# A change to a kernel

A Trainium2 kernel in raw Bass. Each change is traced through the code before it is run; then its result is given, and at the end why.

## The inputs

From the reference program:

~~~python
D_MODEL = 1024
BATCH = 1
SEQ = 2048
DEPTH = 1
DEC_BATCH = 8
DEC_SEQ = 4
PAST_LEN = 8192
PAGE_SIZE = 128
HEAD_DIM = 64
D_SB = D_MODEL // 2
H_SB = D_SB // HEAD_DIM
CH_MLP = 128
D_MLP = D_MODEL - D_SB
G_MLP = D_MLP // CH_MLP
D_MIX = D_SB + D_MLP
D_IN = 3 * D_SB + 2 * D_MLP
CHUNK = 128
Q_BLOCK = 128
D_FF = 2816
CONV_W = 3
N_MOD = 6
SB_BIAS_INIT = -8.0
EPS = 1e-6
kernel_name = 'hymba_style_stickbreak_gmlp_convffn_step'
_drawn_inputs = setup_inputs
def setup_inputs(seed: int = 0) -> dict:
    key = jax.random.key(seed)
    ks = jax.random.split(key, 24)
    n_pages = PAST_LEN // PAGE_SIZE
    n_used = DEC_BATCH * n_pages
    n_pool = n_used + (n_used + 3) // 4
    nrm = jax.random.normal
    f32 = jnp.float32
    return {
        'x_prompt': nrm(ks[0], (BATCH, SEQ, D_MODEL), f32),
        'x_sample': nrm(ks[1], (DEC_BATCH, DEC_SEQ, D_MODEL), f32),
        'c_prompt': nrm(ks[2], (BATCH, D_MODEL), f32),
        'c_sample': nrm(ks[3], (DEC_BATCH, D_MODEL), f32),
        'cache_k': nrm(ks[4], (DEPTH, n_pool, PAGE_SIZE, H_SB, HEAD_DIM), f32),
        'cache_v': nrm(ks[5], (DEPTH, n_pool, PAGE_SIZE, H_SB, HEAD_DIM), f32),
        'state_conv': nrm(ks[6], (DEPTH, DEC_BATCH, CONV_W - 1, 2 * D_FF), f32),
        'page_table': jax.random.permutation(ks[7], n_pool)[:n_used].reshape(DEC_BATCH, n_pages).astype(jnp.int32),
        'norm1_g': 1.0 + 0.02 * nrm(ks[8], (DEPTH, D_MODEL), f32),
        'norm2_g': 1.0 + 0.02 * nrm(ks[9], (DEPTH, D_MODEL), f32),
        'w_ada': 0.5 * D_MODEL ** -0.5 * nrm(ks[10], (DEPTH, D_MODEL, N_MOD * D_MODEL), f32),
        'b_ada': 0.02 * nrm(ks[11], (DEPTH, N_MOD * D_MODEL), f32),
        'w_in': D_MODEL ** -0.5 * nrm(ks[12], (DEPTH, D_MODEL, D_IN), f32),
        'q_norm_g': 1.0 + 0.02 * nrm(ks[13], (DEPTH, HEAD_DIM), f32),
        'k_norm_g': 1.0 + 0.02 * nrm(ks[14], (DEPTH, HEAD_DIM), f32),
        'sb_bias': SB_BIAS_INIT + 0.5 * nrm(ks[23], (DEPTH, H_SB), f32),
        'v_norm_g': 1.0 + 0.02 * nrm(ks[15], (DEPTH, G_MLP, CH_MLP), f32),
        'w_s': CHUNK ** -0.5 * nrm(ks[16], (DEPTH, G_MLP, CHUNK, CHUNK), f32),
        'b_s': 1.0 + 0.1 * nrm(ks[17], (DEPTH, G_MLP, CHUNK), f32),
        'w_out': D_MIX ** -0.5 * nrm(ks[18], (DEPTH, D_MIX, D_MODEL), f32),
        'w_up': D_MODEL ** -0.5 * nrm(ks[19], (DEPTH, D_MODEL, 2 * D_FF), f32),
        'conv_w': CONV_W ** -0.5 * nrm(ks[20], (DEPTH, CONV_W, 2 * D_FF), f32),
        'conv_b': 0.02 * nrm(ks[21], (DEPTH, 2 * D_FF), f32),
        'w_down': D_FF ** -0.5 * nrm(ks[22], (DEPTH, D_FF, D_MODEL), f32),
    }
def setup_inputs(seed=0):
    import zlib
    import numpy as np
    out = dict(_drawn_inputs(seed))
    spreads = {}
    factors = {'cache_k': 8.0,
     'cache_v': 8.0,
     'norm1_g': 2.974,
     'norm2_g': 8.318,
     'q_norm_g': 8.0,
     'k_norm_g': 7.886,
     'sb_bias': 4.58,
     'v_norm_g': 8.252,
     'b_s': 3.68,
     'conv_b': 8.0}
    for name, (base, spread) in spreads.items():
        noise = np.random.default_rng([zlib.crc32(name.encode()), seed]).standard_normal(out[name].shape)
        drawn = base * np.exp(spread * noise) if base else spread * noise
        out[name] = __import__('jax').numpy.asarray(drawn.astype(out[name].dtype))
    for name, factor in factors.items():
        out[name] = (out[name] * factor).astype(out[name].dtype)
    return out
~~~

## The kernel

This version passes the check below. Parts that the changes do not touch are left out, as marked.

~~~python
import concourse.bass as bass
from concourse import mybir
from contextlib import ExitStack
F32 = mybir.dt.float32
BF16 = mybir.dt.bfloat16
I32 = mybir.dt.int32
ALU = mybir.AluOpType
ACT = mybir.ActivationFunctionType
AX = mybir.AxisListType
P = 128
D = 1024
KT = D // P
SEQ = 2048
NSEQ, TS = 8, 4
S = NSEQ * TS
H, HD = 8, 64
DSB = H * HD
HP = H // 2
G = 4
# ... lines 20 to 23 left out
CT = 512
# ... lines 25 to 29 left out
IN_COLUMNS = {"u": 3 * DSB, "g": 4 * DSB, "q": 0, "k": DSB, "v": 2 * DSB}
def next_inputs(nc, sem, ctx):
    return {"w": ctx.enter_context(nc.sbuf_tensor("in_w", [P, KT, DIN], F32)),
            "hT": ctx.enter_context(nc.sbuf_tensor("in_hT", [P, 2, KT, 2 * P], F32)),
            "hs": ctx.enter_context(nc.sbuf_tensor("in_hs", [P, KT, S], F32)),
            "w_loaded": {kind: sem("in_w_loaded_" + kind) for kind in IN_COLUMNS},
            "sq": ctx.enter_context(nc.sbuf_tensor("in_sq", [P, 2 * DSB], F32)), "rs": ctx.enter_context(nc.sbuf_tensor("in_rs", [P, 2 * P], F32)),
            "x_loaded": [sem(f"in_x_loaded{t}") for t in range(2)], "xs_loaded": sem("in_xs_loaded")}
def load_in_weights(sp, a, nxt, kind):
    col = IN_COLUMNS[kind]
    src = a["w_in"][0].rearrange("(t p) n -> p t n", p=P)[:, :, col:col + DSB]
    sp.dma_start(nxt["w"][:, :, col:col + DSB], src).then_inc(nxt["w_loaded"][kind], 16)
def rows(ap):
    return ap.rearrange("(r p) -> r p", p=P)
def prepare(nc, sem, a, k, nxt):
    with ExitStack() as ctx:
        def sb(name, shape, dt=F32):
            return ctx.enter_context(nc.sbuf_tensor(name, shape, dt))
# ... lines 48 to 70 left out
        def _(sp):
# ... lines 72 to 74 left out
            sp.dma_start(nxt["hT"][:, 0, :, :], x_cols[:, :, 0:2 * P]).then_inc(nxt["x_loaded"][0], 16)
            for kt in range(KT):
                if kt >= 2:
                    sp.wait_ge(mod_part, kt - 1)
                src = a["w_ada"][0].rearrange("(t p) n -> t p n", p=P)[kt]
                sp.dma_start(wada[:, kt % 2, :], src).then_inc(wada_loaded[kt % 2], 16)
            load_in_weights(sp, a, nxt, "u")
            sp.dma_start(nxt["hs"][:], x_cols[:, :, SEQ:SEQ + S]).then_inc(nxt["xs_loaded"], 16)
            sp.dma_start(nxt["hT"][:, 1, :, :], x_cols[:, :, 2 * P:4 * P]).then_inc(nxt["x_loaded"][1], 16)
        @block.gpsimd
        def _(pool):
# ... lines 86 to 105 left out
            pool.affine_select(out=wsT[:], in_=wsT[:], compare_op=ALU.is_ge, fill=0.0, base=0,
                               pattern=[[0, G], [1, P]], channel_multiplier=-1).then_inc(ws_masked, 2)
        @block.scalar
        def _(act):
# ... lines 110 to 121 left out
            for half in range(2):
                if half:
                    act.wait_ge(x_summed, 1)
                src = x0[:, KT // 2 * half:KT // 2 * half + KT // 2, :].rearrange("p t q -> p (t q)")
                act.activation(sq[:], src, ACT.Square).then_inc(x_squared, 1)
# ... lines 127 to 149 left out
        def _(pe):
# ... lines 151 to 171 left out
            for kt in range(KT):
                pe.wait_ge(wada_loaded[kt % 2], 16 * (kt // 2) + 16)
# ... lines 174 to 185 left out
        def _(dve):
# ... lines 187 to 205 left out
            for b, bank in enumerate((pT[:, 0, :], pT[:, 1, :], pT2[:])):
# ... lines 207 to 209 left out
                dve.tensor_tensor(acc[:, rows16, :].rearrange("p (q s) c -> p q s c", q=4),
                                  bank.rearrange("p (s q c) -> p q s c", s=4, q=4)[:, :, :, 0:9], bias, ALU.add).then_inc(mod_added, 1)
            dve.wait_ge(mod_added, 3)
            for w in range(2):
                gain = vecT[:, 48 + 8 * w:56 + 8 * w].unsqueeze(2).to_broadcast([P, KT, 9])
                scale = acc[:, 24 * w + 8:24 * w + 16, :]
                dve.scalar_tensor_tensor(k["gain"][:, w, :, :], scale, 1.0, gain, ALU.add, ALU.mult)
def constants(nc, ctx):
    def sb(name, shape, dt=F32):
        return ctx.enter_context(nc.sbuf_tensor("k_" + name, shape, dt))
    return {
        "ident": sb("ident", [P, P]), "ident_b": sb("ident_b", [P, P], BF16),
        "mask": sb("mask", [P, P], BF16), "mask_s": sb("mask_s", [TS, P]),
        "gain": sb("gain", [P, 2, KT, 9]), "mod": sb("mod", [P, 48, 9]), "ones": sb("ones", [P, P]),
        "vecT": sb("vecT", [P, 240]),
        "bias": sb("bias", [P, 2, H]), "bias_s": sb("bias_s", [P, 2]), "pt": sb("pt", [1, NSEQ * NPAGE], I32),
        "eps": sb("eps", [P, 1]),
    }
def input_constants(nc, ctx):
    def sb(name, shape, dt=F32):
        return ctx.enter_context(nc.sbuf_tensor("k_" + name, shape, dt))
    return {"wsT": sb("wsT", [P, G, P]), "wd": sb("wd", [S, G, S]), "qg": sb("qg", [P, 1]), "kg": sb("kg", [P, HD]),
            "vg": sb("vg", [P, G, P]), "bs": sb("bs", [P, G]), "bs_s": sb("bs_s", [2 * S, G])}
IN_KINDS = "ugqkv"
NPAIR = SEQ // (2 * P)
SAMPLE = -1
def in_events():
    events = [("modulate", 0), ("sums", 0), ("tdiff", "u")]
    groups = list(range(NPAIR - 1)) + [SAMPLE, NPAIR - 1]
    before, late = None, ([], [], [])
# ... lines 240 to 247 stand in the diff
            late = [("mix", p), ("om", p)], [("turn", p, "q"), ("copy", p, "q")], [("turn", p, "om"), ("copy", p, "om")]
            before = p
            continue
        if before != SAMPLE:
            late = turn_k, [], []
        else:
# ... lines 254 to 260 stand in the diff
                   m("g", 7), m("g", 3), *ahead(("stat", 0))]
        events += [m("q", 1), m("g", 4), ("gelu", p, "g"), *ahead(("nsq", 1), ("fold", 1)), m("q", 2), *once(("tdiff", "k")), m("q", 6), m("q", 5), *ahead(("stat", 1)),
                   ("square", p, "g"), ("reduce", p, "g"), m("q", 7), ("hroot", p, "g"), *ahead(("root",)), m("q", 3), ("hnorm", p, "g"),
# ... lines 264 to 273 stand in the diff
        seen[event[0]] = seen.get(event[0], 0) + 1
        at[event] = seen[event[0]]
    return at
IN_EVENTS = in_events()
IN_AT = ordinals(IN_EVENTS)
IN_PRODUCTS = [event[1:] for event in IN_EVENTS if event[0] == "mul"]
IN_UNITS = list(dict.fromkeys((p, kind) for p, kind, part in IN_PRODUCTS))
# ... lines 281 to 287 stand in the diff
    for item in items:
        of[item] = last.get(place(item))
        last[place(item)] = item
    return of
IN_EARLIER = last_users(IN_PRODUCTS, lambda product: in_bank(*product))
SAMPLE_ROW = {"g": 0, "u": 32, "q": 64, "v": 96, "k": 0}
TURNS_OF = [event[1:] + (t,) if event[0] == "turn" else (event[1], "mix", t) for event in IN_EVENTS if event[0] in ("turn", "mix")
            for t in range(1 if event[1] == SAMPLE else 2)]
TURN_AT = {turn: n + 1 for n, turn in enumerate(TURNS_OF)}
def turn_bank(turn):
    p, use, t = turn
# ... lines 299 to 304 stand in the diff
    at = GROUP_ORDER.index(p)
    return GROUP_ORDER[at - 1] if at else None
def project_in(nc, sem, a, k, nxt, dr, out):
    with ExitStack() as ctx:
        def sb(name, shape, dt=F32):
# ... lines 310 to 321 stand in the diff
        prod_done, taken, added = sem("in_product_done"), sem("in_product_taken"), sem("in_product_added")
        squared, folded, statted, rooted, inverted = (sem("in_" + n) for n in ("x_squared", "x_folded", "x_summed", "x_rooted", "x_inverted"))
        scaled, h_ready, hs_ready = sem("in_x_scaled"), sem("in_h_ready"), sem("in_h_sample_ready")
        sums_ready, diffs_ready = sem("in_sums_ready"), sem("in_diffs_ready")
        sq_ready, hss_ready, hroot_ready, hrstd_ready, normed = (sem("in_" + n) for n in ("sq_ready", "hss_ready", "hroot_ready", "hrstd_ready", "normed"))
        gelued, gained, om_ready = sem("in_gelu_done"), sem("in_gained"), sem("in_om_ready")
        turn_done, copied = sem("in_turn_done"), sem("in_turn_copied")
        stored = {use: sem("in_stored_" + use) for use in ("q", "k", "om", "kn", "v", "gv")}
        def tile_of(p, kind, t):
            return raw["v"][rows_at(p, kind), 1, :] if (p, kind) == (SAMPLE, "u") else raw[kind][rows_at(p, kind), t, :]
        def rows_at(p, kind):
            return slice(SAMPLE_ROW[kind], SAMPLE_ROW[kind] + S) if p == SAMPLE else slice(0, P)
        def size(p):
            return S if p == SAMPLE else P
        def tiles(p):
            return 1 if p == SAMPLE else 2
        def nth(name, *which):
            return IN_AT[(name, *which)]
        def prod(product):
            return IN_PRODUCTS.index(product) + 1
        def drained(eng, product):
            if product in IN_ADDED:
                eng.wait_ge(added, IN_ADDED.index(product) + 1)
            else:
                eng.wait_ge(taken, IN_TAKEN.index(product) + 1)
        def stores(p):
            return 16 * (GROUP_ORDER.index(p) + 1)
# ... lines 349 to 359 left out
        def om_count(p, t):
            return sum(tiles(q) for q in GROUP_ORDER[:GROUP_ORDER.index(p)]) + t + 1
        def reduced_before(event):
            return sum(1 for e in IN_EVENTS[:IN_EVENTS.index(event)] if e[0] == "reduce")
        def roots_before(p):
            return nth("root", p) - 1
        def done_scaling(eng, p):
            earlier = [e[1] for e in IN_EVENTS[:IN_EVENTS.index(("root", p))] if e[0] == "root"]
            if earlier and earlier[-1] == SAMPLE:
                eng.wait_ge(hs_ready, 1)
            elif earlier:
                eng.wait_ge(scaled, 2 * earlier[-1])
        block = ctx.enter_context(nc.Block())
        @block.sync
        def _(sp):
            def load_x(p):
                src = a["x_cols"].rearrange("(t p) q -> p t q", p=P)[:, :, 2 * P * p:2 * P * p + 2 * P]
                sp.dma_start(hT[:, p % 2, :, :], src).then_inc(x_loaded[p % 2], 16)
            def cols_of(p):
                return slice(SEQ, SEQ + S) if p == SAMPLE else slice(2 * P * p, 2 * P * p + 2 * P)
            def rows_of(o, p):
                if p == SAMPLE:
                    return out[o + "_s"][0].rearrange("b s h e -> (b s) (h e)")
                return out[o + "_p"][0, 0].rearrange("(n p) h e -> p n (h e)", p=P)[:, 2 * p:2 * p + 2, :]
            def store_rows(o, use, p, tile):
                src = tile[rows_at(p, o), 0, :] if p == SAMPLE else tile[:]
                sp.dma_start(rows_of(o, p), src).then_inc(stored[use], 16)
# ... lines 387 to 405 stand in the diff
                    store_rows("k", "kn", which[0], raw["k"])
                if name == "gain" and which[1] == "g" and which[0] == SAMPLE:
                    sp.wait_ge(gained, IN_AT[event])
                    sp.dma_start(out["gv_s"][0].rearrange("b s g c -> (b s) (g c)"), raw["g"][0:S, 0, :]).then_inc(stored["gv"], 16)
                if name == "copy":
                    store_cols(which[1], which[0])
            for use in ("q", "k", "om", "kn", "v"):
                sp.wait_ge(stored[use], stores(NPAIR - 1))
            sp.wait_ge(stored["gv"], 16)
        @block.tensor
        def _(pe):
            def multiply(p, kind, part):
                product = (p, kind, part)
                R, bank = size(p), pB[in_bank(*product)]
# ... lines 420 to 426 stand in the diff
                    many = "guqv" if kind == "g" else "k"
                    left = [(0, kt) for kt in range(KT)]
                    right = [(1, kt) for kt in range(halfk)] + [(0, kt) for kt in range(halfk)] + [(1, kt) for kt in range(halfk, KT)]
                    for n, (half, kt) in enumerate(left + right):
# ... lines 431 to 438 stand in the diff
                    return
                A11, A12, A21, A22 = tokens_of(p)
# ... lines 441 to 454 stand in the diff
                left, right = {1: (A11, B11), 2: (A12, B21), 6: (S2, T2), 5: (S1, B12), 7: (S3, T3), 3: (S4, B22), 4: (A22, T4)}[part]
                for kt in range(halfk):
                    last = pe.matmul(bank[:, 0:HC], left[:, kt, :], right[:, kt, :], start=kt == 0 and part in (1, 2, 5), stop=kt == halfk - 1,
                                     skip_group_check=part in (6, 7, 4, 3))
                last.then_inc(prod_done, 1)
            def turn_waits(turn):
                earlier = TURN_EARLIER[turn]
                if earlier:
                    if earlier[1] == "mix":
                        pe.wait_ge(om_ready, om_count(earlier[0], earlier[2]))
                    else:
                        pe.wait_ge(copied, COPY_AT[earlier])
            for event in IN_EVENTS:
                name, *which = event
                if name == "mul":
                    multiply(*which)
                elif name == "stat":
# ... lines 472 to 474 left out
                    if p == SAMPLE:
                        pe.wait_ge(squared, nth("nsq", p, half))
                        for kt in range(KT):
                            last = pe.matmul(pS[:, 0:S], k["ones"][:], sq[:, kt * S:kt * S + S], start=kt == 0, stop=kt == KT - 1)
# ... lines 479 to 482 left out
                elif name == "mix":
                    p, R = which[0], size(which[0])
                    pe.wait_ge(gained, nth("gain", p, "g"))
# ... lines 486 to 492 left out
                elif name == "turn":
                    p, use = which
                    R = size(p)
                    if use == "om":
                        pe.wait_ge(om_ready, om_count(p, tiles(p) - 1))
                    elif use == "q":
                        pe.wait_ge(normed, nth("hnorm", p, "q"))
                    else:
                        pe.wait_ge(gained, nth("gain", p, "k"))
                    for t in range(tiles(p)):
                        turn_waits((p, use, t))
                        kind = "u" if use == "om" else use
                        at = rows_at(p, kind)
                        for r in range(HP):
                            last = pe.transpose(pX[turn_bank((p, use, t))][:, r * R:(r + 1) * R], tile_of(p, kind, t)[:, r * P:(r + 1) * P], k["ident"][at, at])
                        last.then_inc(turn_done, 1)
        @block.scalar
        def _(act):
            def free_raw(p, kind):
                earlier = group_before(p)
                if earlier is None:
                    return
                last = tiles(earlier) - 1
                if kind == "u" and p != SAMPLE:
                    before = NPAIR - 2 if earlier == SAMPLE else earlier
                    act.wait_ge(turn_done, TURN_AT[before, "om", tiles(before) - 1])
                if kind == "g":
                    act.wait_ge(turn_done, TURN_AT[earlier, "mix", last])
                    if earlier == SAMPLE:
                        act.wait_ge(stored["gv"], 16)
                if kind == "q":
                    act.wait_ge(turn_done, TURN_AT[earlier, "q", last])
                if kind == "k":
                    act.wait_ge(turn_done, TURN_AT[earlier, "k", last])
                    act.wait_ge(stored["kn"], stores(earlier))
                if kind == "v":
                    act.wait_ge(stored["v"], stores(earlier))
                    if earlier == SAMPLE:
# ... lines 531 to 537 stand in the diff
                if part == "s":
                    for one in "vguq" if kind == "g" else "k":
                        free_raw(p, one)
                        at = rows_at(p, one)
# ... lines 542 to 553 stand in the diff
                return raw[kind][:]
            def complete(p, kind):
                if p == SAMPLE:
                    drained(act, (p, "k" if kind == "k" else "g", "s"))
                else:
                    for part in (7, 3, 4):
                        drained(act, (p, kind, part))
            for event in IN_EVENTS:
                name, *which = event
                if name == "mul" and tuple(which) in IN_TAKEN:
                    take(*which)
                elif name == "nsq":
                    p, half = which
                    if IN_AT[event] > 1:
                        act.wait_ge(statted, IN_AT[event] - 1)
                    if reduced_before(event):
                        act.wait_ge(hss_ready, reduced_before(event))
                    if p == SAMPLE:
                        act.wait_ge(xs_loaded, 16)
                        act.activation(sq[:, 0:KT * S], hs[:].rearrange("p t q -> p (t q)"), ACT.Square).then_inc(squared, 1)
                    else:
                        act.wait_ge(x_loaded[p % 2], 16 * (p // 2) + 16)
                        src = hT[:, p % 2, halfk * half:halfk * half + halfk, :].rearrange("p t q -> p (t q)")
                        act.activation(sq[:], src, ACT.Square).then_inc(squared, 1)
                elif name == "root":
                    p = which[0]
                    n = S if p == SAMPLE else 2 * P
                    act.wait_ge(statted, max(IN_AT[e] for e in IN_EVENTS if e[:2] == ("stat", p)))
                    done_scaling(act, p)
                    act.activation(rs[:, 0:n], pS[:, 0:n], ACT.Sqrt, scale=1.0 / D, bias=k["eps"][:]).then_inc(rooted, 1)
                elif name == "modulate":
# ... lines 585 to 587 left out
                    for kt in range(KT):
                        tile = hT[:, p % 2, kt, :]
                        act.activation(tile, tile, ACT.Identity, scale=k["gain"][:, 0, kt, 0:1], bias=k["mod"][:, kt, 0:1]).then_inc(h_ready, 1)
                elif name == "gelu":
# ... lines 592 to 594 left out
                elif name == "square":
                    p, kind = which
                    if kind == "g":
                        act.wait_ge(gelued, nth("gelu", p, "g"))
                    else:
                        complete(p, kind)
                    act.wait_ge(statted, sum(1 for e in IN_EVENTS[:IN_EVENTS.index(event)] if e[0] == "stat"))
                    if reduced_before(event):
                        act.wait_ge(hss_ready, reduced_before(event))
                    dst = sq[rows_at(p, kind), 0:tiles(p) * DSB].rearrange("p (n e) -> p n e", e=DSB)
                    act.activation(dst, whole(p, kind), ACT.Square).then_inc(sq_ready, 1)
                elif name == "hroot":
                    p, kind = which
                    n, per = tiles(p) * (G if kind == "g" else H), P if kind == "g" else HD
                    act.wait_ge(hss_ready, statistics(p, kind))
                    if statistics(p, kind) > 1:
                        act.wait_ge(hrstd_ready, statistics(p, kind) - 1)
                    at = rows_at(p, kind)
                    act.activation(hroot[at, 0:n], hss[at, 0:n], ACT.Sqrt, scale=1.0 / per, bias=k["eps"][at, :]).then_inc(hroot_ready, 1)
# ... lines 614 to 627 stand in the diff
                        into = dst[:, :, t * R:(t + 1) * R]
                        if use == "q":
                            act.activation(into, src, ACT.Identity, scale=k["qg"][:, 0:1]).then_inc(copied, 1)
                        else:
                            act.activation(into, src, ACT.Copy).then_inc(copied, 1)
        @block.vector
        def _(dve):
            def add(p, kind, part):
                product = (p, kind, part)
                t, half, ahead = {2: (0, 0, 1), 7: (1, 1, 5), 3: (0, 1, 6)}[part]
                dve.wait_ge(prod_done, prod(product))
                drained(dve, (p, kind, ahead))
                dst = raw[kind][:, t, HC * half:HC * half + HC]
                dve.tensor_tensor(dst, dst, pB[in_bank(*product)][:, 0:HC], ALU.add).then_inc(added, 1)
            for event in IN_EVENTS:
                name, *which = event
                if name == "mul" and tuple(which) in IN_ADDED:
                    add(*which)
                elif name == "tdiff":
                    kind, n = which[0], 4 * IN_KINDS.index(which[0])
                    B11, B12, B21, B22 = weights_of(kind)
                    T2, T3, T4 = (tw[kind][:, i, :, :] for i in range(3))
                    dve.wait_ge(w_loaded[kind], 16)
                    for i, (into, one, two) in enumerate(((T3, B22, B12), (B12, B12, B11), (T2, B22, B12), (T4, B21, T2))):
                        if i:
                            dve.wait_ge(diffs_ready, n + i)
                        dve.tensor_tensor(into, one, two, ALU.subtract).then_inc(diffs_ready, 1)
                elif name == "invert":
# ... lines 656 to 659 left out
                    if p == SAMPLE:
                        dve.wait_ge(inverted, IN_AT[event])
# ... lines 662 to 666 left out
                elif name == "reduce":
                    p, kind = which
                    R, n, e = size(p), tiles(p) * (G if kind == "g" else H), P if kind == "g" else HD
                    dve.wait_ge(sq_ready, IN_AT[event])
                    if IN_AT[event] > 1:
                        dve.wait_ge(hroot_ready, IN_AT[event] - 1)
                    at = rows_at(p, kind)
                    dve.reduce_sum(hss[at, 0:n], sq[at, 0:n * e].rearrange("p (h e) -> p h e", e=e), axis=AX.X).then_inc(hss_ready, 1)
                elif name == "hnorm":
# ... lines 676 to 682 left out
                    dve.reciprocal(hrstd[at, 0:n], hroot[at, 0:n]).then_inc(hrstd_ready, 1)
# ... lines 684 to 686 left out
                elif name == "om":
                    p, R = which[0], size(which[0])
                    bs = k["bs_s"] if p == SAMPLE else k["bs"]
                    dve.wait_ge(gelued, nth("gelu", p, "u"))
                    for t in range(tiles(p)):
                        dve.wait_ge(turn_done, TURN_AT[p, "mix", t])
                        for g in range(G):
# ... lines 694 to 698 left out
        def _(pool):
            for event in IN_EVENTS:
                name, *which = event
                if name == "fold":
                    pool.wait_ge(squared, nth("nsq", *which))
                    pool.tensor_tensor(sq[:, 0:4 * P], sq[:, 0:4 * P], sq[:, 4 * P:8 * P], ALU.add).then_inc(folded, 1)
                    pool.wait_ge(folded, 2 * IN_AT[event] - 1)
                    pool.tensor_tensor(sq[:, 0:2 * P], sq[:, 0:2 * P], sq[:, 2 * P:4 * P], ALU.add).then_inc(folded, 1)
                elif name == "scale":
                    p = which[0]
                    pool.wait_ge(inverted, IN_AT["invert", p])
                    for half in range(2):
                        tile = hT[:, p % 2, halfk * half:halfk * half + halfk, :]
                        pool.tensor_tensor(tile, tile, rs[:].unsqueeze(1).to_broadcast([P, halfk, 2 * P]), ALU.mult).then_inc(scaled, 1)
                elif name == "sums":
                    p = which[0]
                    A11, A12, A21, A22 = tokens_of(p)
# ... lines 716 to 727 stand in the diff
                    R = size(p)
                    pool.wait_ge(normed, statistics(p, kind))
                    if kind == "k":
                        tile = raw["k"][0:R, 0:tiles(p), :].rearrange("p n (h e) -> p (n h) e", e=HD)
                        by = k["kg"][0:R, :].unsqueeze(1).to_broadcast([R, tiles(p) * H, HD])
                    else:
                        tile = raw["g"][0:R, 0:tiles(p), :]
                        by = k["vg"][0:R].rearrange("p g c -> p (g c)").unsqueeze(1).to_broadcast([R, tiles(p), DSB])
                    pool.tensor_tensor(tile, tile, by, ALU.mult).then_inc(gained, 1)
KC = 512
NQ = SEQ // P
LAG = 3
RS = 6
PAIRS = 2
LEFT_ROWS = 4
def attention_plan():
    steps, n = [], 0
# ... lines 745 to 752 left out
def attend_prompt(nc, sem, a, k, dr, out, sa):
# ... lines 754 to 763 left out
        at = row_end(n) - (i + 1) * P
# ... lines 765 to 769 left out
    with ExitStack() as ctx:
        def sb(name, shape, dt=F32):
            return ctx.enter_context(nc.sbuf_tensor("at_" + name, shape, dt))
        q = sb("q", [P, PAIRS, SEQ])
        kT, v = sb("kT", [P, PAIRS, SEQ]), sb("v", [P, PAIRS, NQ, P])
# ... lines 775 to 779 left out
        pZ = ctx.enter_context(nc.psum_tensor("at_pZ", [P, 2, 2, KC], F32))
# ... lines 781 to 784 left out
        first_loaded, k_loaded, q_loaded, v_loaded = ([sem(f"at_{n}_loaded{p}") for p in range(PAIRS)] for n in ("first", "k", "q", "v"))
# ... lines 786 to 791 left out
        def _(sp):
            def load(h, p, inputs=False):
                pair = lambda t: dr[t][0:DSB, 0:SEQ].rearrange("(r p) q -> r p q", p=P)[bass.ds(h, 1), :, :]
                part = lambda t, lo, hi: pair(t)[:, :, lo:hi].rearrange("r p q -> p (r q)")
                sp.dma_start(q[:, p, SEQ - P:SEQ], part("qT", SEQ - P, SEQ)).then_inc(first_loaded[p], 16)
                sp.dma_start(kT[:, p, SEQ - KC:SEQ], part("kT", SEQ - KC, SEQ)).then_inc(first_loaded[p], 16)
                if inputs:
                    sa.sp_inputs(sp)
                sp.dma_start(kT[:, p, 0:SEQ - KC], part("kT", 0, SEQ - KC)).then_inc(k_loaded[p], 16)
                sp.dma_start(q[:, p, 0:SEQ - P], part("qT", 0, SEQ - P)).then_inc(q_loaded[p], 16)
                src = out["v_p"][0, 0].rearrange("(n p) h e -> p n (h e)", p=P)[:, :, bass.ds(h * P, P)]
                sp.dma_start(v[:, p, :, :], src).then_inc(v_loaded[p], 16)
            def store(it, p):
                sp.wait_ge(o_copied, NROW * it + NQ * (p + 1) + 2)
                dst = dr["catT"][0:DSB, 0:SEQ].rearrange("(r p) q -> r p q", p=P)[bass.ds(PAIRS * it + p, 1), :, :]
                sp.dma_start(dst.rearrange("r p q -> p (r q)"), oT[:, p, :]).then_inc(oT_stored[p], 16)
# ... lines 808 to 868 left out
        def _(act):
# ... lines 870 to 872 left out
            with act.Fori(0, TURNS) as it:
                for s in range(NS + LAG + 1):
# ... lines 875 to 887 left out
                    if 0 <= s - LAG < NS:
# ... lines 889 to 891 left out
                        act.activation(wT[:, t % 2, 1, c:KC], pW[:, 1, c:KC], ACT.Copy).then_inc(wT_read[1], 1)
                    if 0 <= s - LAG - 1:
                        t = s - LAG - 1
                        p, n, i, lo, hi = steps[t]
                        if lo == 0:
# ... lines 897 to 899 left out
                            act.activation(oT[:, p, i * P:(i + 1) * P], pO[:, 0:P], ACT.Copy).then_inc(o_copied, 1)
        @block.vector
        def _(dve):
# ... lines 903 to 910 left out
            with dve.Fori(0, TURNS) as it:
                dve.wait_ge(stop_ready, NS * it + 2)
                dve.tensor_scalar(bias[:], k["bias"][:, :, bass.ds(2 * PAIRS * it, 2 * PAIRS)], 1.0, None, ALU.mult).then_inc(bias_ready, 1)
                for s in range(NS + LAG):
# ... lines 915 to 919 left out
                    if s < NS:
# ... lines 921 to 925 left out
                        for e in range(2):
                            first = 1.0 if first_key(s) else left[:, e, x1:x1 + 1]
# ... lines 928 to 941 left out
SG = NSEQ // 2
# ... lines 943 to 948 left out
class SampleAttention:
# ... lines 950 to 958 left out
        self.sums = self.vpage[:, 0, 0:2, :]
# ... lines 960 to 972 left out
    def sp_inputs(self, sp):
        cols = lambda t: self.dr[t][0:DSB, SEQ:SEQ + S].rearrange("(r p) q -> p r q", p=P)
        sp.dma_start(self.qraw[:], cols("qT")).then_inc(self.in_loaded, 16)
        sp.dma_start(self.knew[:], cols("kT")).then_inc(self.in_loaded, 16)
        sp.dma_start(self.vnew[:], self.out["v_s"][0].rearrange("b s h e -> s b (h e)")).then_inc(self.in_loaded, 16)
    def sp_pages(self, sp, N, of_keys, j):
        m, g = N // 2, N % 2
        table = "cache_k" if of_keys else "cache_v"
        for sl in range(SG):
# ... lines 982 to 988 left out
            if of_keys:
                src = self.a[table][bass.ds(page, 1), :, :].rearrange("n p e -> p (n e)")
                sp.dma_start(self.kpage[:, j, sl, :], src).then_inc(self.k_loaded, 16)
            else:
                src = self.a[table][0].rearrange("n p h e -> n p (h e)")[bass.ds(page, 1), :, :].rearrange("n p e -> p (n e)")
                sp.dma_start(self.vpage[:, j, sl, :], src).then_inc(self.v_loaded, 16)
    def sp_store(self, sp):
        sp.wait_ge(self.o_ready, 2)
        dst = self.dr["catT"][0:DSB, SEQ:SEQ + S].rearrange("(r p) q -> p r q", p=P)
# ... lines 998 to 1107 left out
    def dve_end(self, dve):
        for g in range(2):
            dve.wait_ge(self.sumT_done, g + 1)
            for hp in range(HP):
                for e in range(2):
                    r, at = slice(HD * e, HD * e + HD), TS * (2 * hp + e)
                    src = self.pZ[g][r, hp * P:(hp + 1) * P].rearrange("p (b c) -> p b c", b=SG)[:, :, at:at + TS]
# ... lines 1115 to 1117 left out
HT = 16
CW = CT + S
OUT, UP, DOWN = "out", "up", "down"
HALVES = KT // 2
def unit_order():
    units = [(OUT, p, 0) for p in range(HALVES)]
    after = {f: [(DOWN, f - 10, 0)] for f in range(10, 14)}
# ... lines 1125 to 1128 left out
UNIT = unit_order()
# ... lines 1130 to 1133 left out
    kind, _, g = UNIT[j]
# ... lines 1135 to 1167 left out
def chunk_plan(c, steps):
    last = c == NCH - 1
    events = []
# ... lines 1171 to 1198 left out
    for event, cost in events:
# ... lines 1200 to 1212 left out
def finish_layer(nc, sem, a, k, dr, out, sa):
    with ExitStack() as ctx:
        sb = lambda name, shape, dt=F32: ctx.enter_context(nc.sbuf_tensor("ff_" + name, shape, dt))
# ... lines 1216 to 1218 left out
        sums = sb("sums", [P, 2, 3, D // 2])
# ... lines 1220 to 1227 left out
        at = 2 * NSEQ * 2 * FT
# ... lines 1229 to 1231 left out
        pB = [ctx.enter_context(nc.psum_tensor(f"ff_pB{n}", [P, 512], F32)) for n in range(4)]
# ... lines 1233 to 1235 left out
        prod_done, taken, added = sem("ff_product_done"), sem("ff_product_taken"), sem("ff_product_added")
        squared, summed, rooted, inverted = sem("ff_squared"), sem("ff_summed"), sem("ff_rooted"), sem("ff_inverted")
        scaled_dve, scaled_pool, h_ready, hs_ready = sem("ff_scaled_dve"), sem("ff_scaled_pool"), sem("ff_h_ready"), sem("ff_h_sample_ready")
        sums_ready, diffs_ready = sem("ff_sums_ready"), sem("ff_diffs_ready")
# ... lines 1240 to 1246 left out
        def prod(c, j, p):
            return NPROD * c + PROD_AT[j, p]
# ... lines 1249 to 1254 left out
        def drained(eng, c, j, p):
            if (j, p) in TAKE_AT:
                eng.wait_ge(taken, len(TAKEN) * c + TAKE_AT[j, p])
            else:
                eng.wait_ge(added, len(ADDED) * c + ADD_AT[j, p])
# ... lines 1260 to 1265 left out
        def moving_of(c, kind, g):
            W, H = width(c), width(c) // 2
            n = min(KT, FT - KT * g) // 2 if kind == DOWN else HALVES
            src, first = (hidden, KT * g % HT) if kind == DOWN else (act_in, 0)
# ... lines 1270 to 1272 left out
        def load_w(eng, c, j):
            before, earlier = slot_before(j)
# ... lines 1275 to 1280 left out
        def prompt_half(c, half):
            H = width(c) // 2
# ... lines 1283 to 1306 left out
        def _(pe):
            def multiply(c, j, p):
                kind, q, g = UNIT[j]
                H = width(c) // 2
                A11, A12, S1, A22, S2, S3, S4 = weights_of(j)
                B11, T1, B21, B22, T2, T3, T4 = moving_of(c, kind, g)
                A, C = pB[2 * (j % 2)][:, 0:H], pB[2 * (j % 2) + 1][:, 0:H]
# ... lines 1314 to 1353 left out
                left, right, into = {1: (A11, B11, A), 2: (A12, B21, C), 6: (S2, T2, A), 5: (S1, T1, C),
# ... lines 1355 to 1360 left out
            def sum_squares(c, half, d):
                H = width(c) // 2
# ... lines 1363 to 1393 left out
        def _(act):
            x_cols = a["x_cols"].rearrange("(r p) q -> p r q", p=P)
            y_cols = out["y_cols"].rearrange("(r p) q -> p r q", p=P)
            def load_in(c):
                act.wait_ge(prod_done, prod(c - 1, AT_UNIT[UP, FT - 1, 0], 4))
                src = dr["catT"].rearrange("(r p) q -> p r q", p=P)[:, :, CT * c:CT * c + CT]
                act.dma_start(act_in[:, :, 0:CT], src).then_inc(in_loaded, 16)
            def load_x(c, q):
                if c:
                    act.wait_ge(y_stored[q], 16 * c)
                act.dma_start(x[:, q:KT:HALVES, 0:width(c)], x_cols[:, q:KT:HALVES, columns(c)]).then_inc(x_loaded[q], 16)
# ... lines 1405 to 1407 left out
            def square(c, q):
# ... lines 1409 to 1411 left out
            def root(c, half):
                H = width(c) // 2
# ... lines 1414 to 1440 left out
            def collect(c, j, p):
                kind, f, g = UNIT[j]
                W, H = width(c), width(c) // 2
                A, C = pB[2 * (j % 2)][:, 0:H], pB[2 * (j % 2) + 1][:, 0:H]
                gr, vr = raw[:, f % 2, 0, 2:2 + W], raw[:, f % 2, 1, 2:2 + W]
                earlier = UNIT[j - 1][1] if j and UNIT[j - 1][0] == UP else None
# ... lines 1447 to 1449 left out
                if kind == UP and p in (1, 6, 5, 4):
# ... lines 1451 to 1453 left out
                    dst = {1: gr[:, 0:H], 6: gr[:, H:W], 5: vr[:, H:W], 4: vr[:, 0:H]}[p]
# ... lines 1455 to 1472 left out
            for c in range(NCH):
                for kind, *which in PLANS[c]:
                    if kind == "mul":
# ... lines 1476 to 1479 left out
                        if p == 4:
                            for u in range(NU):
                                before, earlier = slot_before(u)
# ... lines 1483 to 1501 left out
        def _(dve):
            def difference(c, key, i):
# ... lines 1504 to 1531 left out
                into, one, two = ((B12, B12, B11), (T2, B22, B12), (T3, T2, B11), (T4, B21, T2))[i]
                dve.tensor_tensor(into, one, two, ALU.subtract).then_inc(diffs_ready, 1)
            def add_gated(c, j, p):
                kind, q, g = UNIT[j]
                W, H = width(c), width(c) // 2
                A, C = pB[2 * (j % 2)], pB[2 * (j % 2) + 1]
                bank = C if p in (2, 5, 3) else A
                half, second = (p in (5, 7, 4)), (p in (6, 5, 7, 3))
# ... lines 1540 to 1544 left out
                ahead = {1: None, 2: (j, 1), 6: None, 5: None, 7: (j, 5), 3: (j, 6), 4: None}[p]
# ... lines 1546 to 1555 left out
            def add_sample(j, p, bank, half):
                into = part_s[:, j % 2, int(half), :]
# ... lines 1558 to 1562 left out
            def gate_sample(j, first):
                q = UNIT[j][1]
                part = part_s[:, j % 2, :, :].rearrange("p h (b s) -> p h b s", s=TS)
# ... lines 1566 to 1569 left out
                into = x[:, q:KT:HALVES, CT:CW]
# ... lines 1571 to 1580 left out
            def combine(c, j, p):
                kind, f, g = UNIT[j]
                W, H = width(c), width(c) // 2
                A, C = pB[2 * (j % 2)][:, 0:H], pB[2 * (j % 2) + 1][:, 0:H]
                gr, vr = raw[:, f % 2, 0, 2:2 + W], raw[:, f % 2, 1, 2:2 + W]
                earlier = UNIT[j - 1][1] if j and UNIT[j - 1][0] == UP else None
# ... lines 1587 to 1592 left out
                elif p in (2, 7, 3):
                    dve.wait_ge(prod_done, prod(c, j, p))
                    drained(dve, c, j, {2: 1, 7: 5, 3: 6}[p])
                    dst = {2: gr[:, 0:H], 7: vr[:, H:W], 3: gr[:, H:W]}[p]
# ... lines 1597 to 1622 left out
            def invert(c, half):
                H = width(c) // 2
# ... lines 1625 to 1661 left out
        def _(pool):
# ... lines 1663 to 1689 left out
            def fold(c, q):
                W = width(c)
# ... lines 1692 to 1717 left out
def decoder_step(nc, a, dr, out):
    with ExitStack() as ctx:
        def sem(name):
            return ctx.enter_context(nc.semaphore(name))
# ... lines 1722 to 1727 left out
        sb = lambda name, shape, dt=F32: ctx.enter_context(nc.sbuf_tensor(name, shape, dt))
# ... lines 1729 to 1734 left out
    for j, (kind, q, g) in enumerate(UNIT):
# ... lines 1736 to 1757 left out
def kernel(**inputs):
# ... lines 1759 to 1768 left out
    dr = {n: nc.dram_tensor("scratch_" + n, s, F32).ap() for n, s in SCRATCH.items()}
# ... lines 1770 to 1772 left out
~~~

## The check

Each version is built for the chip and then run in the instruction-level simulator with its race detector on. The run must end, and the outputs must be finite and agree with the reference within bounds. A version can fail by a data race, a semaphore race, a deadlock, NaN or inf, wrong values, a read of memory that it has not written, or a refusal by the build. The simulator fills memory that was never written with NaN and refuses most reads of bytes that still belong to an earlier tile. The race detector takes semaphore waits and drains, with what follows from them, as order. Queue order serves between TensorE's matmuls and transposes, except in the row-tile case below; on another engine it does not order a compute instruction's write after an earlier compute instruction's read, whatever the distance. It also counts as data races, when nothing orders them, two engines on one PSUM bank and 32-partition quadrant, reads included; two matmuls from different row tiles of one tiling mode into one bank and quadrant; and two Pool instructions in which different Q7 cores both read or both write the same 16 partitions, the cores being counted from each operand's start partition. A wait on an engine's compute instruction covers its earlier compute instructions. Most reads of SBUF or PSUM bytes last written under another tensor's name are refused, padding included.

## Change 1, to the kernel above

~~~diff
--- before.py
+++ after.py
@@ -240,8 +240,9 @@
     for p in groups:
         m = lambda kind, part: ("mul", p, kind, part)
         turn_k = [("turn", before, "k"), ("copy", before, "k")] if before is not None else []
+        rest_v = [("mul", before, "v", 4)] if before not in (None, SAMPLE) else []
         if p == SAMPLE:
-            events += [m("g", "s"), *turn_k, m("k", "s"), ("gelu", p, "g"), ("gelu", p, "u"), ("square", p, "g"), ("reduce", p, "g"),
+            events += [*rest_v, m("g", "s"), *turn_k, m("k", "s"), ("gelu", p, "g"), ("gelu", p, "u"), ("square", p, "g"), ("reduce", p, "g"),
                        ("hroot", p, "g"), ("hnorm", p, "g"), ("gain", p, "g"), ("square", p, "q"), ("reduce", p, "q"),
                        ("hroot", p, "q"), ("hnorm", p, "q"), ("square", p, "k"), ("reduce", p, "k"),
                        ("hroot", p, "k"), ("hnorm", p, "k"), ("gain", p, "k")]
@@ -254,7 +255,7 @@
             late = late[0], late[1] + late[2], turn_k
         ahead = lambda *names: [(name[0], p + 1) + tuple(name[1:]) for name in names] if p + 1 < NPAIR else []
         once = lambda *extra: list(extra) if p == 0 else []
-        events += [m("u", 1), m("u", 2), *late[0], *once(("tdiff", "g")), m("u", 6), m("u", 5), *late[1], *once(("nsq", SAMPLE, 0)),
+        events += [m("u", 1), *rest_v, m("u", 2), *late[0], *once(("tdiff", "g")), m("u", 6), m("u", 5), *late[1], *once(("nsq", SAMPLE, 0)),
                    m("u", 7), *late[2], m("u", 3)]
         events += [m("g", 1), m("u", 4), ("gelu", p, "u"), *once(("stat", SAMPLE, 0), ("root", SAMPLE)), m("g", 2),
                    *once(("tdiff", "q"), ("invert", SAMPLE)), m("g", 6), *ahead(("nsq", 0), ("fold", 0)), m("g", 5),
@@ -264,10 +265,11 @@
                    ("gain", p, "g"), *ahead(("invert",), ("scale",))]
         events += [m("k", 1), m("q", 4), m("k", 2), m("k", 6), ("square", p, "q"), ("reduce", p, "q"), m("k", 5), ("hroot", p, "q"),
                    m("k", 7), ("hnorm", p, "q"), ("mix", p), *ahead(("modulate",)), m("k", 3), ("om", p)]
-        events += [m("v", 0), ("turn", p, "om"), ("copy", p, "om"), *ahead(("sums",)), m("k", 4), ("square", p, "k"), ("reduce", p, "k"), ("turn", p, "q"),
-                   ("hroot", p, "k"), ("copy", p, "q"), ("hnorm", p, "k"), ("gain", p, "k"), m("v", 1)]
+        events += [m("v", 1), m("k", 4), ("square", p, "k"), ("reduce", p, "k"), m("v", 2), ("turn", p, "om"), ("copy", p, "om"),
+                   *once(("tdiff", "v")), m("v", 6), ("hroot", p, "k"), ("hnorm", p, "k"), ("gain", p, "k"), m("v", 5), ("turn", p, "q"), ("copy", p, "q"),
+                   m("v", 7), *ahead(("sums",)), m("v", 3)]
         before = p
-    return events + [("turn", before, "k"), ("copy", before, "k")]
+    return events + [("mul", before, "v", 4), ("turn", before, "k"), ("copy", before, "k")]
 def ordinals(events):
     seen, at = {}, {}
     for event in events:
@@ -281,7 +283,7 @@
 IN_ADDED = [product for product in IN_PRODUCTS if product[2] in (2, 7, 3)]
 IN_TAKEN = [product for product in IN_PRODUCTS if product not in IN_ADDED]
 def in_bank(p, kind, part):
-    second = part in (2, 5, 3) or (kind == "v" and part == 1)
+    second = part in (2, 5, 3)
     return 2 * (IN_UNITS.index((p, kind)) % 2) + second
 def last_users(items, place):
     last, of = {}, {}
@@ -299,6 +301,7 @@
     return int(use == "q") if p == SAMPLE else t
 TURN_EARLIER = last_users(TURNS_OF, turn_bank)
 COPIES = [event[1:] + (t,) for event in IN_EVENTS if event[0] == "copy" for t in range(1 if event[1] == SAMPLE else 2)]
+IN_COPIES = [event[1:] for event in IN_EVENTS if event[0] == "copy"]
 COPY_AT = {turn: n + 1 for n, turn in enumerate(COPIES)}
 GROUP_ORDER = list(dict.fromkeys(p for p, kind in IN_UNITS))
 def group_before(p):
@@ -310,12 +313,12 @@
             return ctx.enter_context(nc.sbuf_tensor("in_" + name, shape, dt))
         w, w_loaded, hT, x_loaded, hs, xs_loaded = (nxt[n] for n in ("w", "w_loaded", "hT", "x_loaded", "hs", "xs_loaded"))
         halfk, HC = KT // 2, DSB // 2
-        tw = {kind: sb("t_" + kind, [P, 3, halfk, HC]) for kind in "ugqk"}
+        tw = {kind: sb("t_" + kind, [P, 3, halfk, HC]) for kind in IN_KINDS}
         ss = sb("sums", [P, 4, halfk, P])
         raw = {kind: sb("raw_" + kind, [P, 2, DSB]) for kind in IN_KINDS}
         sq, rs = nxt["sq"], nxt["rs"]
         hss, hroot, hrstd = (sb(n, [P, 2 * H]) for n in ("hss", "hroot", "hrstd"))
-        turned, omT = sb("turned", [P, HP, 2 * P]), sb("omT", [P, G, 2 * P])
+        turned = sb("turned", [P, HP, 2 * P])
         pB = [ctx.enter_context(nc.psum_tensor(f"in_pB{n}", [P, 512], F32)) for n in range(4)]
         pX = [ctx.enter_context(nc.psum_tensor(f"in_pX{n}", [P, 512], F32)) for n in range(2)]
         pS = ctx.enter_context(nc.psum_tensor("in_pS", [P, 512], F32))
@@ -387,19 +390,22 @@
             def store_cols(use, p):
                 for t in range(tiles(p)):
                     sp.wait_ge(copied, COPY_AT[p, use, t])
-                src, o, first = {"q": (turned, "qT", 0), "k": (turned, "kT", 0), "om": (omT, "catT", DSB)}[use]
+                src, o, first = {"q": (turned, "qT", 0), "k": (turned, "kT", 0), "om": (turned, "catT", DSB)}[use]
                 dst = dr[o][first:first + DSB, cols_of(p)].rearrange("(r p) q -> p r q", p=P)
                 sp.dma_start(dst, src[:, :, 0:tiles(p) * size(p)]).then_inc(stored[use], 16)
             for kind in "gqkv":
                 load_in_weights(sp, a, nxt, kind)
             for event in IN_EVENTS:
                 name, *which = event
-                if name == "mul" and which[1:] in (["v", 1], ["g", "s"]):
+                if name == "mul" and which[1:] in (["v", 4], ["g", "s"]):
                     p, kind, part = which
-                    if part == 1 and p + 2 < NPAIR:
-                        sp.wait_ge(prod_done, prod((p, "v", 1)))
-                        load_x(p + 2)
-                    sp.wait_ge(taken, IN_TAKEN.index((p, kind, part)) + 1)
+                    if part == 4:
+                        if p + 2 < NPAIR:
+                            sp.wait_ge(prod_done, prod((p, "v", 4)))
+                            load_x(p + 2)
+                        drained(sp, (p, "v", 7))
+                        drained(sp, (p, "v", 3))
+                    drained(sp, (p, kind, part))
                     store_rows("v", "v", p, raw["v"])
                 if name == "gain" and which[1] == "k":
                     sp.wait_ge(gained, IN_AT[event])
@@ -420,7 +426,7 @@
                 B11, B12, B21, B22 = weights_of(kind)
                 if IN_EARLIER[product]:
                     drained(pe, IN_EARLIER[product])
-                if p == 0 and part in (1, 0):
+                if p == 0 and part == 1:
                     pe.wait_ge(w_loaded[kind], 16)
                 if part == "s":
                     pe.wait_ge(hs_ready, 3)
@@ -431,8 +437,6 @@
                         first, final = n in (0, KT), n in (KT - 1, KT + len(right) - 1)
                         into = slice(HC, DSB) if n >= KT else slice(0, HC)
                         for one in many:
-                            if one == "v" and n >= KT and half == 0:
-                                continue
                             col = IN_COLUMNS[one] + HC * half
                             last = pe.matmul(bank[rows_at(p, one), into], hs[:, kt, :], w[:, kt, col:col + HC], start=first, stop=final)
                     last.then_inc(prod_done, 1)
@@ -441,14 +445,8 @@
                 S1, S2, S3, S4 = (ss[:, n, :, :] for n in range(4))
                 if kind == "u" and part in (1, 2):
                     pe.wait_ge(h_ready, KT * p + (halfk if part == 1 else KT))
-                if kind == "u" and part == 6:
-                    pe.wait_ge(sums_ready, 4 * p + 4)
-                if kind == "v":
-                    for kt in range(KT):
-                        last = pe.matmul(bank[:], hT[:, p % 2, kt, P * part:P * part + P], w[:, kt, IN_COLUMNS["v"]:IN_COLUMNS["v"] + DSB],
-                                         start=kt == 0, stop=kt == KT - 1)
-                    last.then_inc(prod_done, 1)
-                    return
+                if kind == "u" and part in (6, 3):
+                    pe.wait_ge(sums_ready, 4 * p + (3 if part == 6 else 4))
                 if p == 0 and part in (6, 7, 4):
                     pe.wait_ge(diffs_ready, 4 * (IN_KINDS.index(kind)) + {6: 3, 7: 3, 4: 4}[part])
                 T2, T3, T4 = (tw[kind][:, n, :, :] for n in range(3))
@@ -531,7 +529,7 @@
                         act.wait_ge(turn_done, TURN_AT[earlier, "om", last])
             def take(p, kind, part):
                 product = (p, kind, part)
-                if part == (0 if kind == "v" else 1):
+                if part == 1:
                     free_raw(p, kind)
                 bank, into = pB[in_bank(*product)], raw[kind]
                 act.wait_ge(prod_done, prod(product))
@@ -542,12 +540,8 @@
                         last = act.activation(tile_of(p, one, 0), bank[at, :], ACT.Copy)
                     last.then_inc(taken, 1)
                     return
-                elif kind == "v":
-                    dst, src = into[:, part, :], bank[:]
-                else:
-                    t, half = {1: (0, 0), 6: (0, 1), 5: (1, 1), 4: (1, 0)}[part]
-                    dst, src = into[:, t, HC * half:HC * half + HC], bank[:, 0:HC]
-                act.activation(dst, src, ACT.Copy).then_inc(taken, 1)
+                t, half = {1: (0, 0), 6: (0, 1), 5: (1, 1), 4: (1, 0)}[part]
+                act.activation(into[:, t, HC * half:HC * half + HC], bank[:, 0:HC], ACT.Copy).then_inc(taken, 1)
             def whole(p, kind):
                 if p == SAMPLE:
                     return tile_of(p, kind, 0).unsqueeze(1)
@@ -614,14 +608,11 @@
                 elif name == "copy":
                     p, use = which
                     R = size(p)
-                    dst = omT if use == "om" else turned
-                    if use == "om":
-                        if group_before(p) is not None:
-                            act.wait_ge(stored["om"], stores(group_before(p)))
-                    elif use == "k":
-                        act.wait_ge(stored["q"], stores(p))
-                    elif group_before(p) is not None:
-                        act.wait_ge(stored["k"], stores(group_before(p)))
+                    dst = turned
+                    at = IN_COPIES.index((p, use))
+                    if at:
+                        earlier, was = IN_COPIES[at - 1]
+                        act.wait_ge(stored[was], stores(earlier))
                     for t in range(tiles(p)):
                         act.wait_ge(turn_done, TURN_AT[p, use, t])
                         src = pX[turn_bank((p, use, t))][:, 0:HP * R].rearrange("p (r q) -> p r q", q=R)
@@ -716,12 +707,16 @@
                     S1, S2, S3, S4 = (ss[:, n, :, :] for n in range(4))
                     pool.wait_ge(h_ready, KT * p + KT)
                     if p:
-                        pool.wait_ge(prod_done, prod((p - 1, "k", 3)))
+                        pool.wait_ge(prod_done, prod((p - 1, "v", 5)))
                     pool.tensor_tensor(S1, A21, A22, ALU.add).then_inc(sums_ready, 1)
+                    if p:
+                        pool.wait_ge(prod_done, prod((p - 1, "v", 7)))
                     pool.tensor_tensor(S3, A11, A21, ALU.subtract).then_inc(sums_ready, 1)
                     pool.wait_ge(sums_ready, 4 * p + 1)
                     pool.tensor_tensor(S2, S1, A11, ALU.subtract).then_inc(sums_ready, 1)
                     pool.wait_ge(sums_ready, 4 * p + 3)
+                    if p:
+                        pool.wait_ge(prod_done, prod((p - 1, "v", 3)))
                     pool.tensor_tensor(S4, A12, S2, ALU.subtract).then_inc(sums_ready, 1)
                 elif name == "gain":
                     p, kind = which
~~~

### Trace

1. The diff, hunk by hunk.
- `in_events`: `rest_v` defers product (p,v,4) into the next group; v becomes seven products 1,2,6,5,7,3,4; adds `("tdiff","v")`; moves turn/copy q, hroot k, gain k and `sums`. The last v4 goes at the tail.
- `in_bank`: only parts 2, 5, 3 use the second bank.
- `IN_COPIES`: order of the copies into the transposed tile.
- `project_in`: `tw` gains v; `omT` goes; `turned` serves q, k and om.
- SP: the v store and `load_x(p + 2)` hang on (v,4) with `drained` waits.
- PE: the v skip in the sample matmuls goes; the plain v product goes; u6 waits for 3 sums and u3 for 4.
- ACT: `take` treats v like other kinds; copy waits on the preceding store.
- Pool: S1, S3 and S4 wait for v5, v7 and v3 of p-1.

2. Event order. Group 0 ends v1, k4, v2, turn/copy om, tdiff v, v6, v5, turn/copy q, v7, sums(1), v3. Group 1 starts u1, (0,v,4), u2. After group 6, `before` is 6, so SAMPLE starts with (6,v,4). Group 7 has `before == SAMPLE`, so `rest_v` is empty. The tail issues (7,v,4). Every v4 occurs exactly once.

3. Banks. Units run u,g,q,k,v per group. (0,v) is index 4, banks 0 and 1; (1,u) is index 5, banks 2 and 3. Does u1 between v3 and v4 disturb the sum P1+P6+P7 in bank 0? u1 goes to bank 2, so it does not. (6,v) is index 34, bank 0; SAMPLE g is 35, bank 2; SAMPLE k is 36, bank 0, and `drained(pe, IN_EARLIER[product])` makes it follow the take of (6,v,4). (7,u) is 37, bank 2, following SAMPLE g. `start` is set for 1, 2, 5 only; 6, 7, 4 continue bank A and 3 continues on 5 in bank C. Each next product waits for the earlier reader, which also keeps PE and ACT or DVE off one bank.

4. Weight differences. v has index 4, so n = 16. Calls run u, g, q, k, v, and the counts meet 16+i. Does a PE read meet the in-place write of `B12`? v1 reads B11, v2 reads B21. v6 waits `diffs_ready` 19, after T3, B12 and T2; v5, the first B12 reader, follows v6. v7 uses T3, v4 waits 20 for T4. DVE waits `w_loaded["v"]` at 16, and PE waits for it at v1. Between the DVE operations, `wait_ge(diffs_ready, n + i)` orders T3's read of the old B12 before its overwrite.

5. Sample v. The removed `continue` had skipped half 0, k tiles 0 to 3, in the right columns. Those W columns now hold B12-B11, so adding B11 restores B12. Sample g comes after group 6, past the wait for 20. n = 8 still carries `start` for the right columns and n = 19 `stop`; v now matches u, g and q in form.

6. Sums, p = 1. S1 is overwritten after v5(0), S3 after v7(0), S4 after v3(0). Is S2, read by v6(0), protected? It follows Pool's wait for v7(0), and the Trainium skill on TensorE says matmuls start and complete in program order, so v6 is done. Increments are S1, S3, S2, S4: counts 5, 6, 7, 8. u6 waits 7 (S2), u5 and u7 need S1 and S3, both covered, and u3 waits 8. S2's own read of S1 waits 5; S4's read of S2 waits 7. Pool's S4 waits on v3(0), a later event, but v3(0) needs only its bank's drain and old sums. No cycle there. Moving `sums` after `gain` k adds a Pool wait for `normed`, whose ACT and DVE inputs come earlier.

7. hT reload. `load_x(2)` overwrites slot 0, after `prod((0,"v",4))`. Every PE read of hT for group 0 is in this product or earlier. Pool's reads for the sums precede it through u3's wait for four sums. The load for p = 2 is first needed by nsq(2,0) in group 1 after g6, later than the SP event. ACT waits for 32 on `x_loaded[0]`; the increments are separate and ordered.

8. raw v. DVE adds: 2 waits for take 1, 7 for take 5, 3 for take 6, writing (0,left), (1,right), (0,right). Takes 1, 6, 5, 4 fill the remaining assignments. Does the SP store see all four quarters? `drained` on 7, 3 and 4 covers both engines' earlier instructions. At v1 of the next group ACT waits `stored["v"]`, and the first DVE add follows that take. For SAMPLE, `free_raw(SAMPLE, "v")` waits for stores(6), whose SP event precedes g,s. Group 7's v1 also waits for the sample om turn, since sample u lives in raw v.

9. Shared `turned`. Copies run om0, q0, k0, om1, ..., then q(SAMPLE), om(SAMPLE), k(SAMPLE) inside group 7, before om7. Is the predecessor's DMA read ended before each overwrite? `act.wait_ge(stored[was], stores(earlier))` waits its full count; per use, groups keep GROUP_ORDER, so 16*(index+1) is exact. The Trainium skill on DMA asks for the full 16 per transfer; two stores of one use are never in flight together, because intervening copies wait.

10. Deadlock from that sharing. Copy q0 on ACT needs om0 stored. SP issues it at the copy om event, before its wait for gain k. Copy k0 needs q0 stored; SP issues that before its v4 event, and v4 needs only PE, DVE adds and ACT's take, all before copy k0. On PE, turn q waits for copied om, an ACT event placed earlier. hroot k waits for hnorm q, also earlier. At p = 0, v6 waits for tdiff v; DVE reaches it after om, reduce k and add v2, whose inputs precede it. No cycle shows.

11. sq. Square k waits for `complete` (k7, k3, k4) and reduce of q; k4 now precedes it directly. Fold and stat of the next group end earlier through `statted`. The order of statistics is unchanged.

12. Space per partition. `w` 81920 (DIN 2560 from the columns), hT 16384, hs 1024, sq 4096, rs 1024, tw 5*12288 = 61440, ss 8192, raw 20480, hss/hroot/hrstd 192, turned 4096: 198848. Constants: 512+256+256+512+576+1728+512+960+64+8+2048+4 = 7436. Input constants: 2048+512+4+256+2048+16+16 = 4900. Total 211184 bytes against the Trainium skill's about 208 KiB on the SBUF page. About 1,600 bytes remain; alignment padding of a few small tensors should fit. Any tensor held by the outer function lies in lines left out. Keeping `omT` would have exceeded the limit.

13. Accuracy. v uses the fp32 seven-product form already used for u, g, q and k, so only rounding is added. `weights_of` is left out, but it takes the kind.

14. Weighing. No printed line gives a fault. The riskiest access is the overwrite of the shared `turned`, closed by the `stored[was]` wait; next is the S2 overwrite, closed by the v7 wait. The remaining doubt is the narrow SBUF total with unseen outer tensors. The forecast is a pass.

Verdict before the run: it passes the check (chance of passing: 84 in 100).

### Result

The version passed the check. It also gave the right result on a Trainium2 chip.

## Why change 1 passed

A near version deadlocked:

~~~text
DeadlockException: Deadlock detected!
simulate(): machine quiescent with 14 timeline(s) still parked — deadlock:
  Core 0: ACT waits for SP, SP waits for ACT.
  The program has branches, so an instruction said to be still to come may never run.
  Core 0: ACT is stuck at I-3292 (Activation, kernel.py:540): in_stored_v (Sem156) is 96 and must be >= 112. SP I-478 (DMACopy, kernel.py:389) would add 16, but SP is stuck at it; 2 more instructions would add to it.
  Core 0: SP is stuck at I-478 (DMACopy, kernel.py:38
~~~

From that version to this one:

~~~diff
--- before.py
+++ after.py
@@ -243,5 +243,5 @@
         rest_v = [("mul", before, "v", 4)] if before not in (None, SAMPLE) else []
         if p == SAMPLE:
-            events += [m("g", "s"), *rest_v, *turn_k, m("k", "s"), ("gelu", p, "g"), ("gelu", p, "u"), ("square", p, "g"), ("reduce", p, "g"),
+            events += [*rest_v, m("g", "s"), *turn_k, m("k", "s"), ("gelu", p, "g"), ("gelu", p, "u"), ("square", p, "g"), ("reduce", p, "g"),
                        ("hroot", p, "g"), ("hnorm", p, "g"), ("gain", p, "g"), ("square", p, "q"), ("reduce", p, "q"),
                        ("hroot", p, "q"), ("hnorm", p, "q"), ("square", p, "k"), ("reduce", p, "k"),
~~~

The change defers `("mul", before, "v", 4)`, so it can collide most easily with the sample group. When ACT takes `("g", "s")`, its loop over `"vguq"` calls `free_raw(SAMPLE, "v")`, which runs `act.wait_ge(stored["v"], stores(earlier))`. The earlier group is 6, so the wait is for 16*7 = 112. The seventh group's v store needs `drained(sp, (p, kind, part))` for (6,v,4), which is itself a take on ACT. That take must therefore stand before the sample take. `events += [*rest_v, m("g", "s"), ...` puts it there, on PE, ACT and SP alike.

The near version had `m("g", "s"), *rest_v`. Its message shows ACT held with `in_stored_v` at 96, needing 112: groups 0 to 5 are stored. SP is held at I-478 with two more instructions to add. Nine groups store v, so six done plus I-478 plus two fits the sample store, placed first by that order (likely; the message does not name the group). That store waits for ACT's sample take, while ACT waits for a further 16 from SP. The group 6 take stands behind ACT's blocked one. The rule, that each engine runs its list in order and a wait holds what follows, comes from the code's event loops and the message.

The trace in hindsight. The forecast was right. Step 8 decided it: `free_raw(SAMPLE, "v")` "waits for stores(6), whose SP event precedes g,s". That is the property the near version lacked, though step 14 ranked other accesses as riskiest, and step 10 traced the ACT and SP cycle mainly at group 0.

The recounts hold: unit indices 34 to 37, difference counts 19 and 20, sum counts 5 to 8, and 211184 bytes with about 1,600 left to about 212,800.

The result settles the doubt of step 12 about unseen outer tensors, since the build went through, and that of step 13 about accuracy within the check's bounds. Steps 4 and 13 rested on `weights_of`, which is left out. The chip's right result is a reported run of its own.

To carry over. When a group's last product is deferred into the next group in a shared event list, check that it still precedes the first event whose take waits for the store of that group's result, at the special sample group as well as at the ordinary ones.
